# A change to a kernel

A Trainium2 kernel in raw Bass. Each change is traced through the code before it is run; then its result is given, and at the end why.

## The inputs

From the reference program:

~~~python
D_MODEL = 1024
BATCH = 1
SEQ = 512
DEPTH = 1
MIX_WIDTH = D_MODEL
SSM_WIDTH = MIX_WIDTH // 2
SSM_GROUP = 16
SSM_GROUPS = SSM_WIDTH // SSM_GROUP
SSM_STATE = 64
ATTN_WIDTH = MIX_WIDTH - SSM_WIDTH
HEAD_DIM = 64
N_Q_HEADS = ATTN_WIDTH // HEAD_DIM
N_KV_HEADS = 2
Q_PER_KV = N_Q_HEADS // N_KV_HEADS
KV_WIDTH = N_KV_HEADS * HEAD_DIM
IN_WIDTH = SSM_WIDTH + ATTN_WIDTH + 2 * KV_WIDTH
WINDOW = 128
BLOCK = 128
ROPE_DIM = HEAD_DIM // 4
ROPE_THETA = 500000.0
D_FF = -(-8 * D_MODEL // (3 * 256)) * 256
NORM_EPS = 1e-6
DT_MIN = 1e-3
DT_MAX = 1e-1
MASK_VALUE = -1e30
DEPTH_2 = 2
N_MIXERS = 2
N_ATTN_LAYERS = (DEPTH_2 + 1) // 2
N_HGRN_LAYERS = DEPTH_2 // 2
ATTN_HEAD_DIM = 64
ATTN_HEADS = D_MODEL // ATTN_HEAD_DIM
DILATED_PATTERNS = ((128, 1), (512, 4), (2048, 16))
N_GROUPS = len(DILATED_PATTERNS)
ROPE_THETA_2 = 10000.0
HGRN_EXPAND = 128
HGRN_HEADS = D_MODEL // HGRN_EXPAND
HGRN_DK = HGRN_EXPAND
HGRN_DV = D_MODEL // HGRN_HEADS
HGRN_CHUNK = 64
def setup_inputs(seed=0):
    out = dict(first_inputs(seed))
    for name, value in second_inputs(seed + 1).items():
        if name != "x":
            out[name + "_2"] = value
    return out
def setup_inputs(seed=0):
    import zlib
    import numpy as np
    out = dict(_drawn_inputs(seed))
    spreads = {}
    factors = {'ssm_lambda_re': 200.0,
     'b_glu': 5.164,
     'attn_sinks': 7.005,
     'hgrn_norm_g_2': 67.866,
     'lb_logits_2': 8.0,
     'ssm_lambda_im': 35.104,
     'ssm_log_dt': 40.856,
     'ssm_b_re': 48.376,
     'ssm_b_im': 48.768,
     'ssm_c_re': 48.768,
     'ssm_c_im': 48.928}
    for name, (base, spread) in spreads.items():
        noise = np.random.default_rng([zlib.crc32(name.encode()), seed]).standard_normal(out[name].shape)
        drawn = base * np.exp(spread * noise) if base else spread * noise
        out[name] = __import__('jax').numpy.asarray(drawn.astype(out[name].dtype))
    for name, factor in factors.items():
        out[name] = (out[name] * factor).astype(out[name].dtype)
    return out
~~~

## The kernel

This version passes the check below. Parts that the changes do not touch are left out, as marked.

~~~python
from contextlib import ExitStack
import numpy as np
import concourse.bass as bass
from concourse import mybir
P = 128
T = 512
D = 1024
DC = D // P
TB = T // P
CLASSES = 4
assert CLASSES == TB
HALF = 512
N_PAIR = 16
GW = 32
STEP = 4
CHUNKS = T // STEP
# ... lines 17 to 25 left out
SLAB = 2048
# ... lines 27 to 43 left out
        self.before = before
# ... lines 45 to 49 left out
def plan():
    rows = [("w_in", 5, 8, [2] * 5), ("w_glu", 4, 4, [2, 2]), ("w_out", 4, 8, [2, 2])]
# ... lines 52 to 70 left out
GAIN_AT = dict(zip(GAINS, np.cumsum([0] + GAIN_COLS[:-1]).tolist()))
N_GAIN = sum(GAIN_COLS)
def build(nc, w, x_in, gains_in, lam_in, sink_in, bc_in, c_in, pos_in, iota_in, const_in, freq_in, mask_in, rope2_in,
# ... lines 74 to 78 left out
    KB = 1024
# ... lines 80 to 82 left out
    XH_AT = WL_AT + 16 * KB
    XL_AT = XH_AT + 16 * KB
    H_AT = XL_AT + 16 * KB
    Y_AT = H_AT + 16 * KB
    BIG_AT = Y_AT + 16 * KB
    EX_AT = BIG_AT + 64 * KB
    used = [EX_AT]
    def at(name, offset, shape, dt=f32):
        return nc.alloc_sbuf_tensor_at(name, [P] + list(shape), dt, offset=offset)
    where = {}
    def extra(name, shape, dt=f32):
        size = int(np.prod(shape)) * (2 if dt == bf16 else 4)
        where[name] = used[0]
        used[0] += (size + 31) // 32 * 32
        return at(name, where[name], shape, dt)
# ... lines 98 to 104 left out
    hid_hi = at("hid_hi", BIG_AT, [16, T], f32r)
    hid_lo = at("hid_lo", BIG_AT + 32 * KB, [16, T], f32r)
    x_raw = at("x_raw", Y_AT, [DC, T])
    u = at("u", Y_AT, [4, STEP, CHUNKS])
    q1 = at("q1", Y_AT + 8 * KB, [4, T])
    o1_tok = at("o1_tok", BIG_AT + 16 * KB, [TB, HALF])
    mask_raw = at("mask_raw", H_AT, [6 * P])
    bc = at("bc", H_AT + 12 * KB, [4, N_PAIR, 16])
    ab_re = at("ab_re", BIG_AT, [STEP, N_PAIR, GW])
    ab_neg = at("ab_neg", BIG_AT + 8 * KB, [STEP, N_PAIR, GW])
    ca_re = at("ca_re", BIG_AT + 16 * KB, [STEP, N_PAIR, GW])
    ca_im = at("ca_im", BIG_AT + 24 * KB, [STEP, N_PAIR, GW])
    lw = at("lw", BIG_AT + 32 * KB, [2, STEP, 4, P])
    ang_low = at("ang_low", BIG_AT + 32 * KB, [N_PAIR, CHUNKS])
    ab_part = at("ab_part", BIG_AT + 32 * KB, [4, STEP, N_PAIR, 16])
    cos_c = at("cos_c", BIG_AT + 48 * KB, [N_PAIR, CHUNKS])
    sin_c = at("sin_c", BIG_AT + 56 * KB, [N_PAIR, CHUNKS])
    sq1 = at("sq1", XH_AT + 8 * KB, [4, T])
    s_re = at("s_re", XH_AT, [N_PAIR, CHUNKS])
    v_re = at("v_re", XH_AT + 8 * KB, [N_PAIR, CHUNKS])
    s_im = at("s_im", XL_AT, [N_PAIR, CHUNKS])
    v_im = at("v_im", XL_AT + 8 * KB, [N_PAIR, CHUNKS])
    k_tau = at("k_tau", H_AT, [4, STEP, P])
    k1 = at("k1", H_AT + 8 * KB, [T])
    v1 = at("v1", H_AT + 10 * KB, [T])
    v1_tok = at("v1_tok", H_AT + 12 * KB, [TB, P])
    rot1 = at("rot1", BIG_AT, [2, T])
    p1 = at("p1", BIG_AT + 4 * KB, [4, 4 * P])
    p1_t = at("p1_t", BIG_AT + 12 * KB, [2, 4 * P])
    qkv = at("qkv", BIG_AT, [2, PAIR_TILES, T])
    v_tok = at("v_tok", BIG_AT + 36 * KB, [2, GROUPS, TB, P])
    p2 = at("p2", BIG_AT + 48 * KB, [2, 4 * P])
    p2_t = at("p2_t", BIG_AT + 52 * KB, [2, 4 * P])
    o_near = at("o_near", BIG_AT + 56 * KB, [2, TB, 64])
    o_class = at("o_class", BIG_AT + 58 * KB, [2, 2, CLASSES, 66])
    o2_tok = at("o2_tok", Y_AT, [TB, D])
    hg_q = at("hg_q", BIG_AT, [2, T])
    hg_s = at("hg_s", BIG_AT + 4 * KB, [2, T])
    hg_k = at("hg_k", BIG_AT + 8 * KB, [2, T])
    hg_v = at("hg_v", BIG_AT + 12 * KB, [2, T])
    f_cum = at("f_cum", BIG_AT + 16 * KB, [2, T])
    q_dec = at("q_dec", BIG_AT + 20 * KB, [2, T])
    k_dec = at("k_dec", BIG_AT + 24 * KB, [2, T])
    hg_o = at("hg_o", BIG_AT + 32 * KB, [HG_HEADS, T])
    xo_lo = at("xo_lo", BIG_AT + 32 * KB, [HG_HEADS, T], f32r)
    xo_hi = at("xo_hi", BIG_AT + 48 * KB, [HG_HEADS, T], f32r)
# ... lines 151 to 155 left out
    ident, swap1, ones = (consts[:, n, :] for n in range(3))
# ... lines 157 to 162 left out
    lam = extra("lam", [3, N_PAIR])
    par = extra("par", [28, N_PAIR])
    power = extra("power", [2, STEP + 1, N_PAIR])
    gin = extra("gin", [2, STEP, N_PAIR])
    iota = extra("iota", [CHUNKS])
# ... lines 168 to 171 left out
    root = extra("root", [T])
    rstd = extra("rstd", [T])
    by_token = extra("by_token", [4, TB])
    tmp = extra("tmp", [4, T])
    c_re = extra("c_re", [N_PAIR, GW])
    c_im = extra("c_im", [N_PAIR, GW])
    assert used[0] <= nc.sbuf_usable_end, used[0] - nc.sbuf_usable_end
    ca_part = [at("ca_part0", where["sq"], [STEP, N_PAIR, 16]), at("ca_part1", where["tmp"] + 4 * KB, [STEP, N_PAIR, 16]),
# ... lines 180 to 185 stand in the diff
    run_mask = at("run_mask", where["rope_c"], [T])
    stat = at("stat", where["c_im"], [4, 16])
    half_glu = at("half_glu", where["c_im"] + 256, [4])[:, :]
    near_max = at("near_max", where["c_im"] + 512, [2, 2, TB])
    near_sum = at("near_sum", where["c_im"] + 576, [2, 2, TB])
    mix = at("mix", where["c_im"] + 640, [5, 2 * TB])
    o_far = at("o_far", where["root"], [2, TB, 66])
    rope_cc = at("rope_cc", where["sq"], [T])
    rope_sc = at("rope_sc", where["sq"] + 2 * KB, [T])
    lbp = at("lbp", where["c_im"] + 256, [6, HG_HEADS])
    start_mask = at("start_mask", where["rope_s"], [T])
    state = at("state", where["tmp"] + 2 * KB, [8, P])
    acc, acc_sq = tmp[:, 0, :], tmp[:, 1, :]
    m1, m2, m_class = masks[:, 0:256], masks[:, 256:512], masks[:, 512:768]
    def gain(name, c):
        return gains[:, GAIN_AT[name] + c:GAIN_AT[name] + c + 1]
    def to_classes(bank):
        return bank.rearrange("p (u r) -> p r u", r=CLASSES)
    def by_phase(bank):
        return bank.rearrange("p (c l) -> p l c", l=STEP)
    def in_classes(tile):
        return tile.rearrange("p (r u) -> p r u", r=CLASSES)
    def chunk(buf, c):
        if isinstance(c, int):
            return buf[:, c, :]
        return buf[:, ds(c, 1), :].rearrange("p a t -> p (a t)")
    ps = nc.alloc_psum_tensor("ps", [P, 8, T], f32)
    SUM, MEAN, ROW = 7, 6, 6
    O_LAST = 4
    SPREAD_MEAN = 4
    SPREAD = {"pre_mix": SUM, "ssm": 3, "post_mix": 5, "pre_ffn": 4, "post_ffn": 5,
# ... lines 217 to 219 left out
    def counts(rows):
        at_, n = {}, 0
        for name, c in rows:
            at_[name] = n
            n += c
        return at_
    XB = counts([("w_in", 8), ("w_glu", 4), ("w_out", 8), ("gate_up", 8), ("attn_in", 8), ("attn_out", 8),
# ... lines 227 to 244 left out
    PR = {name: k for k, name in enumerate(
        ["lr", "dt", "z", "k", "f", "e", "two_k", "em1", "mag", "th", "r", "r_turn", "r_hi", "r_lo", "sin", "sin_half",
         "c1", "am1", "ai", "den", "nr", "ni", "fr", "fi", "t0", "t1", "mag2", "mag4"])}
    def sem(name):
        return nc.alloc_semaphore(name)
# ... lines 250 to 256 left out
    xlo_ready = sem("xlo_ready")
# ... lines 258 to 279 left out
    consts_ready = sem("consts_ready")
# ... lines 281 to 285 left out
    sines_ready = sem("sines_ready")
    rope_ang = sem("rope_ang")
    rope_ready = sem("rope_ready")
    pads_zero = sem("pads_zero")
    ab_ready, ca_ready = sem("ab_ready"), sem("ca_ready")
    lw_done, lw_ready = sem("lw_done"), sem("lw_ready")
    kt_done, kt_ready, kt_zero = sem("kt_done"), sem("kt_ready"), sem("kt_zero")
    angle_ready, table_ready = sem("angle_ready"), sem("table_ready")
# ... lines 294 to 299 stand in the diff
    vt1_done, vt1_ready = sem("vt1_done"), sem("vt1_ready")
    kr1_swap, kr1_ready = sem("kr1_swap"), sem("kr1_ready")
    qr1_swap, qr1_ready = sem("qr1_swap"), sem("qr1_ready")
    s1_done = sem("s1_done")
    max1_ready = sem("max1_ready")
    p1_ready = sem("p1_ready")
    p1t_done, p1t_ready = sem("p1t_done"), sem("p1t_ready")
    o1_done, o1_ready = sem("o1_done"), sem("o1_ready")
# ... lines 308 to 363 left out
    def next_width(st, c):
        own = c < len(st.body) - 1 or st.trips > 1
        after = [s for s in STAGES.values() if s.before is st] if c == len(st.body) - 1 else []
# ... lines 367 to 377 left out
    def run(eng, st, body):
        if st.trips == 1:
            body(0, False)
        elif st is LAST:
# ... lines 382 to 387 left out
    with nc.Block() as block:
# ... lines 389 to 418 left out
            for c in range(DC):
                sp.wait_ge(result_ready, c + 1)
                sp.dma_start(out[:, c, :], h[:, c, :]).then_inc(out_done, 16)
            sp.wait_ge(out_done, 16 * DC)
        @block.gpsimd
        def _(pool):
            for pads in (ab_re, ab_neg, ca_re, ca_im):
                last = pool.memset(pads[:, :, :, :], 0.0)
# ... lines 427 to 432 stand in the diff
                    last = pool.tensor_tensor(acc_sq if c else acc, y[:, c, :], y[:, c, :], ALU.mult)
                    if c:
                        pool.drain()
                        last = pool.tensor_tensor(acc, acc, acc_sq, ALU.add)
                    if c < DC - 2:
                        pool.drain()
                last.then_inc(acc_ready, 1)
            def send(pa, old):
# ... lines 441 to 443 left out
                pool.sem_inc(sums_sent, 1)
# ... lines 445 to 454 left out
        def _(pe):
# ... lines 456 to 474 left out
            def bank_read(st, t):
                before = st.before
                if before is None:
# ... lines 478 to 529 left out
            def out_chunk(st, xs, c, k):
                slot = (st.slab0 + c) % 2
                pe.wait_ge(xlo_ready, XB[st.name] + k + 1)
# ... lines 533 to 544 left out
            def dense(name, operand=None, xs=None, hid=None, beside=None, begun=0):
                st = STAGES[name]
                if name in PAIRED:
                    read_out(st.before, st)
                    first_pair(st, xlo_ready, XB[operand], beside)
# ... lines 550 to 553 left out
                if operand or hid is not None:
                    first_slab(st, xs, hid_ready if hid is not None else xlo_ready,
                               hid if hid is not None else XB[operand], None, range(begun, st.kc))
# ... lines 557 to 566 left out
            def sum_chunk(name, n, c):
# ... lines 568 to 571 left out
                token_sum(SUM, sq[:, j % 2, :], c == 0, c == n - 1).then_inc(sq_used, 1)
# ... lines 573 to 577 left out
            def spread(bank, column):
                for b in range(TB):
                    last = pe.transpose(ps[:, bank, b * P:(b + 1) * P], column[:, b:b + 1].to_broadcast([P, P]), ident)
# ... lines 581 to 584 left out
            def row_sum(name, k):
# ... lines 586 to 588 left out
                pe.matmul(ps[:, SUM, :], ones, sq[:, (SB[name] + k) % 2, :], start=k == 0, stop=k == DC - 1).then_inc(sq_used, 1)
            def turn_row(nth):
                pe.wait_ge(row_ready, nth)
                for b in range(TB):
                    last = pe.matmul(ps[:, ROW, b:b + 1], root[0:1, b * P:(b + 1) * P], one[0:1, :], start=b == 0, stop=True,
                                     skip_group_check=True)
                last.then_inc(row_turned, 1)
            def acc_sum(name):
                pe.wait_ge(root_ready, SK[name])
                pe.wait_ge(acc_ready, ACC[name] + 1)
                token_sum(SUM, acc, True, False)
                pe.wait_ge(sq_ready, SB[name] + 1)
                token_sum(SUM, sq[:, SB[name] % 2, :], False, True).then_inc(sq_used, 1)
                spread_rstd(name)
            def turn_input(part):
                j, n = divmod(part, 2)
                if part == 0:
                    pe.wait_ge(ab_ready, 1)
                if j:
                    pe.wait_ge(lw_ready, 2 * j + n - 1)
                ab = (ab_re, ab_neg)[n]
                for i in range(4):
                    last = pe.transpose(ps[:, 2 + n, i * P:(i + 1) * P],
# ... lines 612 to 624 stand in the diff
                pe.wait_ge(wlo_ready, st.slab0 + c + 1)
                for m in range(2):
                    t = 2 * c + m
                    if t >= len(W_IN_BANKS):
                        pe.wait_ge(tile_free["dve"], t + 1 - len(W_IN_BANKS))
                    o = ps[:, W_IN_BANKS[t % len(W_IN_BANKS)], :]
                    for k in range(st.kc):
                        a, nth = (m * st.kc + k) * P, m * st.kc + k
                        if c == 1 and nth == 3:
                            spread_rstd("pre_mix")
                        if c == 4 and TURN_FROM <= nth < TURN_FROM + 2 * STEP:
# ... lines 636 to 640 left out
            pe.wait_ge(consts_ready, 16)
            st = STAGES["w_in"]
            first_slab(st, None, xlo_ready, XB["w_in"], lambda k: sum_chunk("pre_mix", DC, k))
            for c in range(1, 5):
                w_in_slab(c)
            def ssm_in(bt):
                if bt:
                    pe.wait_ge(bu_free, bt)
                for ii in range(2):
                    i = 2 * bt + ii
                    for n in range(2):
                        for l in range(STEP):
                            for q in range(4):
                                rows, at_ = slice(GW * q, GW * q + GW), 2 * P * n + P * ii
                                last = pe.matmul(ps[:, 2 + q, at_:at_ + P], lw[rows, n, l, i, :], u[rows, i, l, :],
                                                 start=l == 0, stop=l == STEP - 1)
                last.then_inc(bu_done, 1)
            def ssm_direct(i):
                if i >= 2:
                    pe.wait_ge(pre_gelu, i - 1)
                for tau in range(STEP):
                    pe.matmul(ps[:, (6, SUM)[i % 2], P * tau:T], k_tau[:, i, tau, :],
                              u[:, i, 0:STEP - tau, :].rearrange("p l c -> p (l c)"), start=tau == 0, stop=False,
                              skip_group_check=True)
            def ssm_out(i):
                for l in range(STEP):
                    for ca, v in ((ca_re, v_re), (ca_im, v_im)):
                        for q in range(4):
                            last = pe.matmul(ps[GW * q:GW * q + GW, (6, SUM)[i % 2], P * l + 1:P * l + P],
                                             ca[:, l, 4 * i + q, :], v[:, 4 * i + q, 0:CHUNKS - 1], start=False,
                                             stop=l == STEP - 1 and ca is ca_im, skip_group_check=True)
                last.then_inc(yssm_done, 1)
            def turn_tokens1():
# ... lines 674 to 677 left out
                for b in range(TB):
                    last = pe.transpose(ps[:, 0, b * P:(b + 1) * P], v1[:, b * P:(b + 1) * P], ident)
                last.then_inc(vt1_done, 1)
            pe.wait_ge(lw_ready, 2 * STEP)
            pe.wait_ge(tile_free["dve"], STAGES["w_in"].tiles - 2)
            ssm_in(0)
            direct_weights()
            pe.wait_ge(kt_ready, 1)
            pe.wait_ge(root_ready, SK["pre_mix"] + 1)
            ssm_direct(0)
            ssm_direct(1)
            ssm_in(1)
# ... lines 690 to 695 stand in the diff
                    ssm_out(2 * bt + ii)
                if bt == 0:
                    turn_tokens1()
            pe.wait_ge(mask_ready, 1)
            pe.wait_ge(vt1_ready, 1)
            pe.wait_ge(kr1_ready, 1)
            glu_st = STAGES["w_glu"]
# ... lines 703 to 712 left out
            def turn1(s):
                i, hh, b, n = STEPS1[s]
                pe.wait_ge(p1_ready, s + 1)
                if s == 0:
                    pe.wait_ge(pre_gelu, 4)
                if s >= 2:
                    pe.wait_ge(p1t_ready, s - 1)
                for m in range(2):
                    for j in range(n):
                        last = pe.transpose(ps[:, (5, SUM)[s % 2], (m * n + j) * P:(m * n + j + 1) * P],
                                            p1[:, s % 4, (2 * m + j) * P:(2 * m + j + 1) * P], ident)
                last.then_inc(p1t_done, 1)
            def glu_part(s):
                for unit in range(GLU_FROM[s], GLU_FROM[s + 1]):
                    t, k = divmod(unit, glu_st.kc)
                    slot = (glu_st.slab0 + t // 2) % 2
                    if unit == 0:
                        pe.wait_ge(xlo_ready, XB["w_glu"] + glu_st.kc)
# ... lines 731 to 748 left out
            def values1(s):
# ... lines 750 to 753 left out
                for m in range(2):
                    for j in range(n):
                        last = pe.matmul(ps[:, 6, 64 * m:64 * m + 64], p1_t[:, s % 2, (m * n + j) * P:(m * n + j + 1) * P],
                                         v1_tok[:, b + 1 - n + j, 64 * hh:64 * hh + 64], start=j == 0, stop=j == n - 1)
# ... lines 758 to 772 left out
            first_slab(STAGES["w_out"], None, xlo_ready, XB["w_out"], chunks=range(2))
            pe.wait_ge(o1_scaled, TB)
            for c in range(4):
                for b in range(TB):
                    last = pe.transpose(ps[:, 4 + c, b * P:(b + 1) * P], o1_tok[:, b, c * P:(c + 1) * P], ident)
# ... lines 778 to 795 left out
            def scores2(pa, old, b):
# ... lines 797 to 799 left out
                for hh in range(2):
                    rows = slice(64 * hh, 64 * hh + 64)
                    pe.matmul(ps[:, 2 + hh, 0:near * P], qkv[rows, old, 0, b * P:(b + 1) * P],
                              qkv[rows, old, 1, (b + 1 - near) * P:(b + 1) * P], start=True, stop=True)
                for g in range(1, GROUPS):
                    for hh in range(2):
                        rows = slice(64 * hh, 64 * hh + 64)
                        last = pe.matmul(ps[:, 2 + hh, (1 + g) * P:(2 + g) * P], qkv[rows, old, 3 * g, b * P:(b + 1) * P],
# ... lines 808 to 868 left out
            def turn_output(c, bank):
                if c == 0:
                    pe.wait_ge(vtok_ready, 3 * HEAD_PAIRS)
                elif c < DC - 1:
                    pe.wait_ge(xlo_ready, XB["attn_out"] + c)
# ... lines 874 to 902 left out
            def dense_normed(name, part, layer, xs=None, hid=None, operand=None, begun=0):
# ... lines 904 to 911 left out
                for t in range(4 if paired else st.body[0], DC):
# ... lines 913 to 923 left out
                    for k in range(st.kc):
                        if (t, k) == shift_point:
                            pe.wait_ge(root_ready, SK[mean])
                            pe.wait_ge(y_ready, out + 1)
                            pe.matmul(ps[:, SUM, :], ones, y[:, 0, :], start=True, stop=True).then_inc(acc_summed, 1)
# ... lines 929 to 943 left out
                token_sum(SUM, sq[:, j % 2, :], False, True).then_inc(sq_used, 1)
# ... lines 945 to 1031 left out
            def first_triple():
                pe.wait_ge(whi_ready, st.slab0 + 1)
                for c, k in TRIPLE_ORDER:
                    slot, js = (st.slab0 + c) % 2, (0, 1) if c == 0 else (2,)
                    if c == 0:
                        pe.wait_ge(xhi_ready, XB["hgrn_in"] + k + 1)
# ... lines 1038 to 1049 left out
                    if c == 0:
                        pe.wait_ge(xlo_ready, XB["hgrn_in"] + k + 1)
# ... lines 1052 to 1071 left out
        def _(act):
            small = [(lam, lam_in), (sink, sink_in), (freq, freq_in),
                     (pos, pos_in), (iota, iota_in), (bc, bc_in), (c_re, c_in[:, 0]), (c_im, c_in[:, 1]),
# ... lines 1075 to 1077 left out
            act.dma_start(consts[:, :, :], const_in).then_inc(consts_ready, 16)
# ... lines 1079 to 1081 left out
            def split_hi(st, c, i, unready=False):
# ... lines 1083 to 1088 left out
                act.activation(w_hi[:, slot, 0:width], raw[:, slot, 0:width], ACT.Copy).then_inc(whi_ready, 1)
            def part_hi(event, c, src, scale=1.0):
                act.activation(chunk(x_hi, c), src, ACT.Copy, scale=scale).then_inc(xhi_ready, 1)
# ... lines 1092 to 1096 left out
            def take_root(name, n, width, e=0):
# ... lines 1098 to 1101 left out
                act.activation(root4, ps[:, SUM, 0:TB], ACT.Sqrt, bias=eps[:, e:e + 1], scale=1.0 / width) \
                   .then_inc(root_ready, 1)
            act.wait_ge(raw_ready[0], 16)
            act.activation(w_hi[:, 0, :], raw[:, 0, :], ACT.Copy).then_inc(whi_ready, 1)
            act.wait_ge(gains_ready, 16)
            for c in range(DC):
                if c % 4 == 0:
                    act.wait_ge(x_ready[c // 4], 16)
                part_hi("w_in", c, x_raw[:, c, :], gain("g_pre_mix", c))
# ... lines 1111 to 1118 left out
            act.activation(par[:, PR["sin"], :], par[:, PR["r"], :], ACT.Sin)
            act.activation(par[:, PR["sin_half"], :], par[:, PR["r"], :], ACT.Sin, scale=0.5).then_inc(sines_ready, 1)
            def sin_cos(co, si, angle, unit):
                act.activation(co, angle, ACT.Abs, scale=unit)
                act.activation(si, angle, ACT.Sin, scale=unit)
                act.drain()
# ... lines 1125 to 1127 left out
            act.activation(masks[:, :], mask_raw[:, :], ACT.Copy)
            act.activation(ident_b[:, :], ident, ACT.Copy).then_inc(mask_ready, 1)
            split_hi(w_in, 2, 0)
            act.wait_ge(angle_ready, 1)
            sin_cos(cos_c[:, :, :], sin_c[:, :, :], sin_c[:, :, :], 2 * PI_IN).then_inc(table_ready, 1)
            split_hi(w_in, 3, 0)
            split_hi(w_in, 4, 0)
            for j in range(STEP):
                for n, sign in enumerate((1.0, -1.0)):
                    act.wait_ge(lw_done, 2 * j + n + 1)
                    act.activation(lw[:, n, STEP - 1 - j, :, :].rearrange("p a c -> p (a c)"), ps[:, 2 + n, :],
                                   ACT.Copy, scale=sign).then_inc(lw_ready, 1)
            act.wait_ge(kt_zero, 1)
            act.wait_ge(kt_done, 1)
            for q in range(4):
                rows = slice(GW * q, GW * q + GW)
# ... lines 1144 to 1156 stand in the diff
            def gate(c, i):
                act.wait_ge(tile_done, st.tile0 + 2 * c + 2 + 4 * i)
                act.wait_ge(tile_free["dve"], st.free0 + 2 * c - 2 + 4 * i)
                act.wait_ge(gains_ready, 16)
                act.activation(tmp[:, c, :], ps[:, GLU_BANKS[2 * c + 1], :], ACT.Tanh, bias=half_glu[:, 2 * i + c:2 * i + c + 1],
                               scale=0.5)
                act.drain()
                act.activation(tmp[:, c, :], tmp[:, c, :], ACT.Copy, bias=0.5, scale=0.5).then_inc(gate_ready, 1)
# ... lines 1165 to 1167 left out
            act.activation(half_glu, gains[:, GAIN_AT["b_glu"] + 4:GAIN_AT["b_glu"] + 8], ACT.Copy, scale=0.5)
            act.drain()
# ... lines 1170 to 1185 left out
            def row_square(b):
                act.wait_ge(o1_ready, 13 + b)
                act.drain()
# ... lines 1189 to 1197 left out
            act.drain()
# ... lines 1199 to 1205 left out
            for c in range(4):
                act.wait_ge(o1t_done, c + 1)
                part_hi("w_out", 4 + c, ps[:, 4 + c, :], gain("g_attn", c))
# ... lines 1209 to 1230 left out
            for c in range(DC):
                act.wait_ge(y_ready, YB["res_mix"] + c + 1)
                part_hi("gate_up", c, h[:, c, :], gain("g_pre_ffn", c))
                square("pre_ffn", c, h[:, c, :])
            act.wait_ge(sq_used, SB["pre_ffn"] + DC)
            act.activation(root[0:1, :], ps[0:1, SUM, :], ACT.Copy).then_inc(row_ready, 1)
# ... lines 1237 to 1239 left out
            for n in range(2):
                def gated(st, c, i, n=n):
# ... lines 1242 to 1247 left out
                    act.activation(chunk(hid_hi, k), tmp[:, 3, :], ACT.Copy).then_inc(hid_half, 1)
# ... lines 1249 to 1260 left out
            def attention(p, sub, i, project, attend):
                old, pa = 1 - sub, p - 1
                for j in range(10):
                    if first(p) and j == 0:
                        split_hi(st, 1, 0)
                    if project and j <= 8 and j % 2 == 0 and not (first(p) and j <= 2):
# ... lines 1267 to 1270 left out
                        act.activation(w_hi[:, n0 % 2, :], raw[:, n0 % 2, :], ACT.Copy).then_inc(whi_ready, 1)
# ... lines 1272 to 1293 left out
                    if project and j <= 8:
# ... lines 1295 to 1299 left out
                        if j % 3 != 2:
# ... lines 1301 to 1304 left out
                            for a in range(4):
                                to, at_ = 32 * a, 32 * (a ^ 1)
# ... lines 1307 to 1314 left out
            def value_out(p, sub, t):
                act.wait_ge(vt2_done, 3 * p + t // 3 + 1)
                act.activation(v_tok[:, sub, t // 3, :, :].rearrange("p a c -> p (a c)"), ps[:, 7, :],
                               ACT.Copy).then_inc(vtok_ready, 1)
# ... lines 1319 to 1332 left out
            def hidden(key):
                def body(st, c, i):
                    for m in range(2):
# ... lines 1336 to 1340 left out
                        act.drain()
                        act.activation(chunk(hid_hi, k), tmp[:, t % 2, :], ACT.Square).then_inc(hid_half, 1)
                return body
            def flat_trips(st, body):
                paired = st.name in OUT_PAIRED
                if paired:
# ... lines 1347 to 1349 left out
                    for half, done in enumerate((half_hi, whi_ready)):
                        cols = slice(SLAB // 2 * half, SLAB // 2 * half + SLAB // 2)
                        act.activation(w_hi[:, slot, cols], raw[:, slot, cols], ACT.Copy).then_inc(done, 1)
# ... lines 1353 to 1359 left out
            def normed_out(name, layer, part):
# ... lines 1361 to 1363 left out
                def body(c, i):
                    for m in range(st.body[c]):
                        t = st.cum[c] + m + st.cum[-1] * i
                        if t == shift:
                            act.wait_ge(acc_summed, nth + 1)
                            act.activation(root[:, :], ps[:, SUM, :], ACT.Copy, scale=1.0 / P).then_inc(root_ready, 1)
# ... lines 1370 to 1397 left out
            def split_next(hd, par, i, n):
# ... lines 1399 to 1403 left out
                act.activation(w_hi[:, slot, 0:width], raw[:, slot, 0:width], ACT.Copy).then_inc(whi_ready, 1)
# ... lines 1405 to 1412 left out
            def step(hd, par, i, project, attend):
# ... lines 1414 to 1434 left out
                if attend:
                    act.wait_ge(oh_done, a + 1)
                    act.activation(sq[:, 0, :], ps[:, SUM if project else O_LAST, :], ACT.Square).then_inc(sq_ready, 1)
                if project:
                    act.wait_ge(tile_done, st.tile0 + 3 * hd + 3)
                    act.activation(hg_v[:, par, :], banks[2], ACT.Copy).then_inc(tile_free["act"], 1)
# ... lines 1441 to 1445 left out
            def head_hi(hd):
                act.wait_ge(oh_ready, hd + 1)
                act.activation(chunk(xo_hi, hd), chunk(hg_o, hd), ACT.Copy).then_inc(xhi_ready, 1)
# ... lines 1449 to 1459 left out
        def _(dve):
            tt, ts, stt, settle = dve.tensor_tensor, dve.tensor_scalar, dve.scalar_tensor_tensor, dve.drain
# ... lines 1462 to 1468 left out
            def second_lo(name, half):
                n0 = STAGES[name].slab0 + 1
                slot = n0 % 2
                cols = slice(SLAB // 2 * half, SLAB // 2 * half + SLAB // 2)
# ... lines 1473 to 1476 left out
            def next_lo(st, half):
                slot, cols = st.slab0 % 2, slice(SLAB // 2 * half, SLAB // 2 * half + SLAB // 2)
# ... lines 1479 to 1482 left out
            def part_lo(event, c, src):
                dve.wait_ge(xhi_ready, XB[event] + c + 1)
                tt(chunk(x_lo, c), src, chunk(x_hi, c).bitcast(f32), ALU.subtract).then_inc(xlo_ready, 1)
            def part_lo_gain(event, c, src, scale):
                dve.wait_ge(xhi_ready, XB[event] + c + 1)
                stt(x_lo[:, c, :], src, scale, x_hi[:, c, :].bitcast(f32), ALU.mult, ALU.subtract).then_inc(xlo_ready, 1)
# ... lines 1489 to 1500 left out
            tt(w_lo[:, 0, :], raw[:, 0, :], w_hi[:, 0, :].bitcast(f32), ALU.subtract).then_inc(wlo_ready, 1)
# ... lines 1502 to 1541 left out
            stt(col("em1"), col("two_k"), -1.0, col("t0"), ALU.add, ALU.add)
            ts(col("k"), col("th"), float(1 / TWO_PI), ROUND, ALU.mult, ALU.add)
            settle()
            ts(col("mag"), col("em1"), 1.0, None, ALU.add)
            ts(col("k"), col("k"), ROUND, None, ALU.subtract)
# ... lines 1547 to 1549 left out
            ts(col("r"), col("r"), PI_IN, -PI_IN, ALU.min, ALU.max)
            settle()
            ts(col("r_turn"), col("r"), float(1 / TWO_PI), None, ALU.mult).then_inc(turn_ready, 1)
            settle()
            ts(col("t1"), col("r_turn"), 65536.0, ROUND, ALU.mult, ALU.add)
            dve.tensor_copy(col("r_lo"), col("r"))
            settle()
            ts(col("r_hi"), col("t1"), ROUND, 1 / 65536.0, ALU.subtract, ALU.mult)
            settle()
            reduce_turns(col("r_lo"), col("r_hi"), 0)
            ts(col("r_lo"), col("r_lo"), float(1 / TWO_PI), None, ALU.mult).then_inc(turn_ready, 1)
            dve.tensor_copy(tmp[:, 1, :], pos[:, :])
            settle()
            ts(tmp[:, 1, :], tmp[:, 1, :], freq[:, 0:1], None, ALU.mult)
            settle()
            ts(tmp[:, 0, :], tmp[:, 1, :], float(1 / TWO_PI), ROUND, ALU.mult, ALU.add)
            settle()
            ts(tmp[:, 0, :], tmp[:, 0, :], ROUND, None, ALU.subtract)
            settle()
            reduce_turns(tmp[:, 1, :], tmp[:, 0, :], 0)
            ts(tmp[:, 1, :], tmp[:, 1, :], PI_IN, -PI_IN, ALU.min, ALU.max).then_inc(rope_ang, 1)
            def input_powers():
                dve.wait_ge(sines_ready, 1)
                tt(col("c1"), col("sin_half"), col("sin_half"), ALU.mult)
                tt(col("ai"), col("mag"), col("sin"), ALU.mult)
                settle()
                stt(col("c1"), col("c1"), -2.0, col("mag"), ALU.mult, ALU.mult)
# ... lines 1577 to 1590 left out
                tt(col("ni"), col("ni"), col("t0"), ALU.subtract)
# ... lines 1592 to 1598 left out
                ts(power[:, 0, 1, :], col("am1"), 1.0, None, ALU.add)
# ... lines 1600 to 1606 left out
                tt(power[:, 0, 2, :], col("t0"), col("t1"), ALU.subtract)
                ts(power[:, 1, 2, :], col("den"), 2.0, None, ALU.mult)
# ... lines 1609 to 1611 left out
                product(gin[:, 0, :, :], gin[:, 1, :, :], (power[:, 0, 0:STEP, :], power[:, 1, 0:STEP, :]),
                        col("fr"), col("fi"), STEP)
            def product(out_re, out_im, many, one_re, one_im, n):
                parts = [tmp[:, 2, 64 * k:64 * k + n * N_PAIR].rearrange("p (j a) -> p j a", j=n) for k in range(4)]
                one_re, one_im = (one.unsqueeze(1).to_broadcast([P, n, N_PAIR]) for one in (one_re, one_im))
# ... lines 1617 to 1621 left out
                tt(out_re, parts[0], parts[1], ALU.subtract)
                tt(out_im, parts[2], parts[3], ALU.add)
                settle()
            def by_power(table):
                return table.unsqueeze(3).to_broadcast([P, STEP, N_PAIR, 16])
            def each_power(n):
                return bc[:, n, :, :].unsqueeze(1).to_broadcast([P, STEP, N_PAIR, 16])
            def input_matrix():
# ... lines 1630 to 1634 left out
                for g in range(2):
                    rows, cols = slice(64 * g, 64 * g + 64), slice(16 * g, 16 * g + 16)
                    tt(ab_re[rows, :, :, cols], ab_part[rows, 0], ab_part[rows, 1], ALU.subtract)
                    last = stt(ab_neg[rows, :, :, cols], ab_part[rows, 2], -1.0, ab_part[rows, 3], ALU.mult, ALU.subtract)
                settle()
                dve.sem_inc(ab_ready, 1)
            def output_matrix():
                p_re, p_im = by_power(power[:, 0, 1:STEP + 1]), by_power(power[:, 1, 1:STEP + 1])
                dve.wait_ge(rope_ready, 1)
                tt(ca_part[0][:, :, :, :], p_re, each_power(0), ALU.mult)
                tt(ca_part[1][:, :, :, :], p_im, each_power(1), ALU.mult)
                tt(ca_part[2][:, :, :, :], p_im, each_power(0), ALU.mult)
                settle()
                for g in range(2):
                    rows, cols = slice(64 * g, 64 * g + 64), slice(16 * g, 16 * g + 16)
                    tt(ca_re[rows, :, :, cols], ca_part[0][rows], ca_part[1][rows], ALU.subtract)
                settle()
                tt(ca_part[0][:, :, :, :], p_re, each_power(1), ALU.mult)
# ... lines 1653 to 1659 stand in the diff
            r_hi, r_lo, r_turn = (col(n).unsqueeze(2).to_broadcast([P, N_PAIR, CHUNKS]) for n in ("r_hi", "r_lo", "r_turn"))
            ang, turns, low = sin_c[:, :, :], cos_c[:, :, :], ang_low[:, :, :]
            def angles_begin():
                tt(turns, steps, r_turn, ALU.mult)
                tt(ang, steps, r_hi, ALU.mult)
                settle()
                ts(turns, turns, ROUND, None, ALU.add)
                tt(low, steps, r_lo, ALU.mult)
                settle()
            def angles_end():
                stt(turns, turns, ROUND, ang, ALU.subtract, ALU.subtract)
                settle()
                tt(ang, low, turns, ALU.subtract)
                settle()
                ts(ang, ang, 0.5, -0.5, ALU.min, ALU.max).then_inc(angle_ready, 1)
# ... lines 1675 to 1677 left out
            def take(t):
                dve.wait_ge(tile_done, t + 1)
                bank = ps[:, W_IN_BANKS[t % len(W_IN_BANKS)], :]
                if t < 4:
                    tt(u[:, t, :, :], by_phase(bank), by_phase(rstd[:, :]), ALU.mult).then_inc(tile_free["dve"], 1)
# ... lines 1683 to 1694 left out
            input_powers()
            take(4)
            take(5)
            split_lo(st, 3, 0)
            input_matrix()
            take(6)
            take(7)
            split_lo(st, 4, 0)
# ... lines 1703 to 1716 stand in the diff
                some = slice(8 * bt, 8 * bt + 8)
                re, im = (ps[:, 2:6, 2 * P * n:2 * P * n + 2 * P].rearrange("p q (s c) -> p q s c", s=2) for n in range(2))
                cos, sin, out_re, out_im, more_re, more_im = (
                    buf.rearrange("p (s q) c -> p q s c", s=2) for buf in
                    (cos_c[:, some, :], sin_c[:, some, :], v_re[:, some, :], v_im[:, some, :], part_re[:, :, :], part_im[:, :, :]))
                dve.wait_ge(table_ready, 1)
                dve.wait_ge(bu_done, bt + 1)
                tt(out_re, re, cos, ALU.mult)
                tt(more_re, im, sin, ALU.mult)
                tt(out_im, im, cos, ALU.mult)
                tt(more_im, re, sin, ALU.mult).then_inc(bu_free, 1)
                settle()
                tt(out_re, out_re, more_re, ALU.add)
                tt(out_im, out_im, more_im, ALU.subtract)
                settle()
                for pr in range(8 * bt, 8 * bt + 8):
                    mag = par[:, PR["mag4"], pr:pr + 1].to_broadcast([P, CHUNKS])
# ... lines 1734 to 1739 stand in the diff
                    flat(buf[:, some, :]) for buf in (cos_c, sin_c, s_re, s_im, v_re, v_im))
# ... lines 1741 to 1751 stand in the diff
            demodulate(0)
            modulate(1)
            demodulate(1)
            def rotate1(tile, bank, n):
                tt(rot1[:, n % 2, :], ps[:, bank, :], rope_s[:, :], ALU.mult)
                tt(tile, tile, rope_c[:, :], ALU.mult)
                settle()
                return tt(tile, tile, rot1[:, n % 2, :], ALU.add)
# ... lines 1760 to 1776 stand in the diff
                at_ = GAIN_AT["b_glu"] + 2 * i + c
                stt(y[:, 2 * i + c, :], ps[:, GLU_BANKS[2 * c], :], gains[:, at_:at_ + 1], tmp[:, c, :], ALU.add,
                    ALU.mult).then_inc(tile_free["dve"], 2)
                settle()
                dve.sem_inc(y_ready, 1)
            def maximum1(s):
                i, hh, b, n = STEPS1[s]
# ... lines 1784 to 1789 left out
                stt(st_[:, 2:4], st_[:, 0:2], 0.125, sinks, ALU.mult, ALU.max)
                settle()
                ts(st_[:, 4:6], st_[:, 2:4], -1.0, None, ALU.mult)
                tt(st_[:, 6:8], sinks, st_[:, 2:4], ALU.subtract).then_inc(max1_ready, 1)
            def scale1(s):
# ... lines 1795 to 1801 left out
                for m in range(2):
                    at_ = 256 * i + 128 * m + 64 * hh
                    last = ts(o1_tok[:, b, at_:at_ + 64], ps[:, 6, 64 * m:64 * m + 64], st_[:, 12 + m:13 + m], None, ALU.mult)
# ... lines 1805 to 1807 left out
            part_lo("w_glu", 3, tmp[:, 3, :])
            rotate_q1(2)
            for s in range(16):
# ... lines 1811 to 1814 left out
                dve.tensor_copy(p1_t[:, s % 2, 0:2 * n * P], ps[:, (5, SUM)[s % 2], 0:2 * n * P]).then_inc(p1t_ready, 1)
# ... lines 1816 to 1827 left out
            def merge(c):
                stt(y[:, c, :], y[:, c, :], gain("g_ssm", c), scale, ALU.mult, ALU.mult).then_inc(merge_ready, 1)
# ... lines 1830 to 1836 left out
            for b in range(TB):
                ts(o1_tok[:, b, :], o1_tok[:, b, :], rstd4[:, b:b + 1], None, ALU.mult).then_inc(o1_scaled, 1)
# ... lines 1839 to 1843 left out
            for c in range(4):
                part_lo_gain("w_out", 4 + c, ps[:, 4 + c, :], gain("g_attn", c))
# ... lines 1846 to 1868 left out
            def keep(t, bank):
                ts(chunk(y, t), bank, 1.0, None, ALU.mult).then_inc(tile_free["dve"], 1)
            def keep_and_tell(t, bank):
                ts(chunk(y, t), bank, 1.0, None, ALU.mult).then_inc(tile_free["dve"], 1)
                settle()
                dve.sem_inc(y_ready, 1)
            def add_and_tell(t, bank):
                tt(chunk(y, t), bank, chunk(y, t), ALU.add).then_inc(tile_free["dve"], 1)
                settle()
                dve.sem_inc(y_ready, 1)
            def residual(t, bank):
                stt(chunk(y, t), chunk(h, t), ALPHA, bank, ALU.mult, ALU.add).then_inc(tile_free["dve"], 1)
            def residual_and_tell(t, bank):
                residual(t, bank)
                settle()
                dve.sem_inc(y_ready, 1)
            def post_norm(name, g, after):
                scale = invert(name)
                for c in range(DC):
                    stt(y[:, c, :], y[:, c, :], gain(g, c), scale, ALU.mult, ALU.mult)
# ... lines 1889 to 1907 left out
            for n in range(2):
                def gated(st, c, i, n=n):
                    k = c + 2 * i
                    for m in range(2):
# ... lines 1912 to 1917 left out
                        if m == 0:
                            dve.sem_inc(gate_scaled, 1)
# ... lines 1920 to 1923 left out
                    tt(chunk(hid_lo, k), tmp[:, 3, :], chunk(hid_hi, k).bitcast(f32), ALU.subtract).then_inc(hid_ready, 1)
# ... lines 1925 to 1928 left out
            def join(pair, sub):
                def flat(buf):
                    return buf.rearrange("p h b -> p (h b)")
# ... lines 1932 to 1942 left out
                tt(mixed, lows, far_max, ALU.subtract).then_inc(mix_half, 1)
# ... lines 1944 to 1963 left out
            def attention(p, sub, i, project, attend):
                old, pa = 1 - sub, p - 1
                for j in range(10):
# ... lines 1967 to 1972 left out
                    if attend and j in (1, 3, 5, 7):
# ... lines 1974 to 1977 left out
                        dve.sem_inc(s2_seen, 1)
# ... lines 1979 to 1985 left out
                        ts(o_class[:, old, :, b, 64], st_[:, 2:4], -0.125, None, ALU.mult).then_inc(max2_ready, 1)
# ... lines 1987 to 2006 left out
                    if project and j >= 1 and (j - 1) % 3 != 2:
# ... lines 2008 to 2012 left out
                        cos, sin = (rope_c, rope_s) if j < 4 else (rope_cc, rope_sc)
# ... lines 2014 to 2038 left out
            def normed_out(name, layer, part):
# ... lines 2040 to 2042 left out
                def third_lo(half):
                    slot, cols = st.slab0 % 2, slice(SLAB // 2 * half, SLAB // 2 * half + SLAB // 2)
# ... lines 2045 to 2062 left out
                def body(c, i):
                    for m in range(st.body[c]):
# ... lines 2065 to 2067 left out
                        if t < shift and part == "mix":
                            stt(y[:, t, :], h[:, t, :], ALPHA, bank, ALU.mult, ALU.add).then_inc(tile_free["dve"], 1)
# ... lines 2070 to 2072 left out
                        dve.sem_inc(y_ready, 1)
# ... lines 2074 to 2087 left out
                        if t == DC - 2:
                            dve.sem_inc(folded, 1)
# ... lines 2090 to 2100 left out
            def layer_norm(layer, part, n, after):
# ... lines 2102 to 2104 left out
                ts(mean4, ps[:, MEAN, 0:TB], 1.0 / D, None, ALU.mult).then_inc(mean4_ready, 1)
# ... lines 2106 to 2109 left out
                stt(var4, ps[:, SUM, 0:TB], 1.0 / D, var4, ALU.mult, ALU.subtract).then_inc(var4_ready, 1)
# ... lines 2111 to 2150 left out
            tt(lbp[:, 3, :], l1, lbp[:, 4, :], ALU.subtract).then_inc(lb_half, 1)
# ... lines 2152 to 2167 left out
            def head_lo(hd):
                dve.wait_ge(xhi_ready, XB["hgrn_out"] + hd + 1)
                tt(chunk(xo_lo, hd), chunk(hg_o, hd), chunk(xo_hi, hd).bitcast(f32), ALU.subtract).then_inc(xlo_ready, 1)
            def finish(a, bank):
                dve.wait_ge(root_ready, SK["head0"] + a + 1)
                dve.reciprocal(rstd[:, :], root[:, :]).then_inc(rstd_ready, 1)
# ... lines 2174 to 2176 left out
            def step(hd, par, project, attend):
# ... lines 2178 to 2196 left out
                if project:
# ... lines 2198 to 2211 left out
                    stt(k_dec[:, par, :], hg_k[:, par, :], rest_, f_run[:, :], ALU.mult, ALU.mult).then_inc(dec_ready, 1)
# ... lines 2213 to 2269 left out
def layout(a):
# ... lines 2271 to 2275 left out
    rows = w_out[HALF:].reshape(2, 4, 64, D).transpose(1, 0, 2, 3).reshape(HALF, D)
# ... lines 2277 to 2321 left out
    b_re, b_im, c_re, c_im = (a["ssm_b_re"][0], a["ssm_b_im"][0], a["ssm_c_re"][0].transpose(0, 2, 1),
# ... lines 2323 to 2339 left out
~~~

## The check

Each version is built for the chip and then run in the instruction-level simulator with its race detector on. The run must end, and the outputs must be finite and agree with the reference within bounds. A version can fail by a data race, a semaphore race, a deadlock, NaN or inf, wrong values, a read of memory that it has not written, or a refusal by the build. The simulator fills memory that was never written with NaN and refuses most reads of bytes that still belong to an earlier tile. The race detector takes semaphore waits and drains, with what follows from them, as order. Queue order serves between TensorE's matmuls and transposes, except in the row-tile case below; on another engine it does not order a compute instruction's write after an earlier compute instruction's read, whatever the distance. It also counts as data races, when nothing orders them, two engines on one PSUM bank and 32-partition quadrant, reads included; two matmuls from different row tiles of one tiling mode into one bank and quadrant; and two Pool instructions in which different Q7 cores both read or both write the same 16 partitions, the cores being counted from each operand's start partition. A wait on an engine's compute instruction covers its earlier compute instructions. Most reads of SBUF or PSUM bytes last written under another tensor's name are refused, padding included.

## Change 1, to the kernel above

~~~diff
--- before.py
+++ after.py
@@ -180,6 +180,8 @@
                at("ca_part2", where["tmp"], [STEP, N_PAIR, 16])]
     part_re = at("part_re", where["tmp"], [N_PAIR // 2, CHUNKS])
     part_im = at("part_im", where["tmp"] + 4 * KB, [N_PAIR // 2, CHUNKS])
+    pool_part = at("pool_part", BIG_AT + 8 * KB, [N_PAIR // 2, CHUNKS])
+    d_diag = at("d_diag", where["root"], [4, P])
     pos = at("pos", where["tmp"], [T], i32)
     swapped = at("swapped", where["tmp"] + 2 * KB, [2, T])
     a_mask = at("a_mask", where["c_re"], [T])
@@ -294,6 +296,8 @@
     bu_done = sem("bu_done")
     bu_free = sem("bu_free")
     v_ready = sem("v_ready")
+    scanned, v_im_ready = sem("scanned"), sem("v_im_ready")
+    diag_ready = sem("diag_ready")
     yssm_done = sem("yssm_done")
     pre_gelu = sem("pre_gelu")
     gate_ready = sem("gate_ready")
@@ -427,6 +431,16 @@
             last.then_inc(pads_zero, 1)
             pool.wait_ge(mask_ready, 1)
             pool.memset(k_tau[:, :, :, :], 0.0).then_inc(kt_zero, 1)
+            def flat(buf):
+                return buf.rearrange("p a c -> p (a c)")
+            cos, sin, re, im, out_im = (flat(buf[:, 0:8, :]) for buf in (cos_c, sin_c, s_re, s_im, v_im))
+            more_im = flat(pool_part[:, :, :])
+            pool.wait_ge(kt_done, 1)
+            pool.wait_ge(scanned, 1)
+            pool.tensor_tensor(out_im, im, cos, ALU.mult)
+            pool.tensor_tensor(more_im, re, sin, ALU.mult)
+            pool.drain()
+            pool.tensor_tensor(out_im, out_im, more_im, ALU.add).then_inc(v_im_ready, 1)
             def accumulate(name, event):
                 for c in range(DC - 1):
                     pool.wait_ge(y_ready, YB[event] + c + 1)
@@ -612,13 +626,18 @@
                                         ab[:, j, 4 * i:4 * i + 4, :].rearrange("p a c -> p (a c)"), ident)
                 last.then_inc(lw_done, 1)
             def direct_weights():
+                pe.wait_ge(diag_ready, 1)
                 for i in range(4):
                     for tau in range(STEP):
+                        at_ = GW * (STEP * i + tau)
                         for ab, cc in ((ab_re, c_re), (ab_neg, c_im)):
                             for q in range(4):
-                                at_ = GW * (STEP * i + tau)
                                 last = pe.matmul(ps[GW * q:GW * q + GW, 6, at_:at_ + GW], ab[:, tau, 4 * i + q, :],
-                                                 cc[:, 4 * i + q, :], start=cc is c_re, stop=cc is c_im)
+                                                 cc[:, 4 * i + q, :], start=cc is c_re, stop=cc is c_im and tau > 0)
+                        if tau == 0:
+                            for q in range(4):
+                                last = pe.matmul(ps[GW * q:GW * q + GW, 6, at_:at_ + GW], ident[:, GW * q:GW * q + GW],
+                                                 d_diag[:, i, GW * q:GW * q + GW], start=False, stop=True)
                 last.then_inc(kt_done, 1)
             def w_in_slab(c):
                 slot = (st.slab0 + c) % 2
@@ -690,6 +709,8 @@
             pe.wait_ge(ca_ready, 1)
             for bt in range(BATCHES):
                 pe.wait_ge(v_ready, bt + 1)
+                if bt == 0:
+                    pe.wait_ge(v_im_ready, 1)
                 for ii in range(2):
                     if bt:
                         ssm_direct(2 * bt + ii)
@@ -1144,13 +1165,18 @@
                 last = act.activation(k_tau[rows, :, :, rows],
                                       ps[rows, 6, :].rearrange("p (i j c) -> p i j c", i=4, j=STEP), ACT.Copy)
             last.then_inc(kt_ready, 1)
-            act.wait_ge(vt1_done, 1)
-            act.activation(v1_tok[:, :, :].rearrange("p a c -> p (a c)"), ps[:, 0, :], ACT.Copy).then_inc(vt1_ready, 1)
             for i in range(4):
-                act.wait_ge(pre_gelu, i + 1)
-                if i >= 2:
+                if i == 2:
+                    act.wait_ge(vt1_done, 1)
+                    act.activation(v1_tok[:, :, :].rearrange("p a c -> p (a c)"), ps[:, 0, :], ACT.Copy).then_inc(vt1_ready, 1)
+                act.wait_ge(yssm_done, i + 1)
+                if i < 2:
+                    act.wait_ge(v_ready, 2)
+                else:
                     act.wait_ge(xlo_ready, XB["w_glu"] + i - 1)
-                act.activation(tmp[:, 2 + i % 2, :], tmp[:, i % 2, :], ACT.Gelu_apprx_tanh)
+                act.activation(tmp[:, 2 + i % 2, :].rearrange("p (c l) -> p l c", l=STEP),
+                               ps[:, (6, SUM)[i % 2], :].rearrange("p (l c) -> p l c", l=STEP), ACT.Gelu_apprx_tanh) \
+                   .then_inc(pre_gelu, 1)
                 act.drain()
                 part_hi("w_glu", i, tmp[:, 2 + i % 2, :])
             st = STAGES["w_glu"]
@@ -1653,7 +1679,7 @@
                 settle()
                 for g in range(2):
                     rows, cols = slice(64 * g, 64 * g + 64), slice(16 * g, 16 * g + 16)
-                    tt(ca_im[rows, :, :, cols], ca_part[0][rows], ca_part[2][rows], ALU.add)
+                    stt(ca_im[rows, :, :, cols], ca_part[0][rows], -1.0, ca_part[2][rows], ALU.mult, ALU.subtract)
                 settle()
                 dve.sem_inc(ca_ready, 1)
             steps = iota[:, :].unsqueeze(1).to_broadcast([P, N_PAIR, CHUNKS])
@@ -1703,14 +1729,11 @@
             output_matrix()
             take(8)
             take(9)
+            dve.wait_ge(consts_ready, 16)
+            for c in range(4):
+                last = ts(d_diag[:, c, :], ident, gain("d", c), None, ALU.mult)
+            last.then_inc(diag_ready, 1)
             settle()
-            def ssm_chunk(c):
-                dve.wait_ge(yssm_done, c + 1)
-                if c >= 2:
-                    dve.wait_ge(xlo_ready, XB["w_glu"] + c - 1)
-                stt(by_phase(tmp[:, c % 2, :]), u[:, c, :, :], gain("d", c),
-                    ps[:, (6, SUM)[c % 2], :].rearrange("p (l c) -> p l c", l=STEP), ALU.mult, ALU.add) \
-                    .then_inc(pre_gelu, 1)
             def flat(buf):
                 return buf.rearrange("p a c -> p (a c)")
             def modulate(bt):
@@ -1734,6 +1757,7 @@
                     for v, s in ((v_re, s_re), (v_im, s_im)):
                         dve.tensor_tensor_scan(s[:, pr, :], mag, v[:, pr, :], 0.0, ALU.mult, ALU.add)
                 settle()
+                dve.sem_inc(scanned, 1)
             def demodulate(bt):
                 some = slice(8 * bt, 8 * bt + 8)
                 cos, sin, re, im, out_re, out_im = (
@@ -1741,11 +1765,13 @@
                 more_re, more_im = flat(part_re[:, :, :]), flat(part_im[:, :, :])
                 tt(out_re, re, cos, ALU.mult)
                 tt(more_re, im, sin, ALU.mult)
-                tt(out_im, im, cos, ALU.mult)
-                tt(more_im, re, sin, ALU.mult)
-                settle()
+                if bt:
+                    tt(out_im, im, cos, ALU.mult)
+                    tt(more_im, re, sin, ALU.mult)
+                settle()
+                if bt:
+                    tt(out_im, out_im, more_im, ALU.add)
                 tt(out_re, out_re, more_re, ALU.subtract)
-                stt(out_im, out_im, -1.0, more_im, ALU.mult, ALU.subtract)
                 settle()
                 dve.sem_inc(v_ready, 1)
             modulate(0)
@@ -1760,17 +1786,13 @@
             def rotate_q1(c):
                 dve.wait_ge(qr1_swap, c + 1)
                 rotate1(q1[:, c, :], Q1_BANKS[c], c).then_inc(qr1_ready, 1)
-            ssm_chunk(0)
-            ssm_chunk(1)
             dve.wait_ge(kr1_swap, 1)
             rotate1(k1[:, :], 3, 1).then_inc(kr1_ready, 1)
             rotate_q1(0)
             part_lo("w_glu", 0, tmp[:, 2, :])
             part_lo("w_glu", 1, tmp[:, 3, :])
-            ssm_chunk(2)
             rotate_q1(1)
             part_lo("w_glu", 2, tmp[:, 2, :])
-            ssm_chunk(3)
             glu_st = STAGES["w_glu"]
             def glu(c, i):
                 dve.wait_ge(gate_ready, c + 1 + 2 * i)
~~~

### Trace

1. The hunks in order.
   - Allocation: `pool_part` at BIG+8K, [8,128] f32, 4 KB. `d_diag` at `where["root"]`, [4,128] f32, 2 KB.
   - Semaphores `scanned`, `v_im_ready`, `diag_ready` are added.
   - Pool: three tensor_tensor instructions form the imaginary demodulation of batch 0.
   - PE `direct_weights`: waits `diag_ready` and adds one identity × `d_diag` matmul per quadrant at tau 0, bank 6.
   - PE, before batch 0 of `ssm_out`: waits `v_im_ready`.
   - ACT: gelu reads banks 6 and SUM directly and increments `pre_gelu`. The `v1_tok` copy moves to i == 2.
   - DVE `output_matrix`: `ca_im` is negated.
   - DVE: writes `d_diag`; `ssm_chunk` is removed.
   - DVE `modulate` increments `scanned`. `demodulate(0)` handles only the real part and the sign of `out_im` flips. The four `ssm_chunk` calls go.

2. Does `pool_part` destroy live bytes? BIG+8K..12K is the first half of `ab_neg`, read by PE in `turn_input` and `direct_weights`. Pool executes `pool.wait_ge(kt_done, 1)` before writing. `kt_done` sits on the last matmul of i=3, tau=3, a c_im one. The Trainium skill ("TensorE: Matmul & The Clock Gate") says matmuls start and complete in program order, so all earlier reads of `ab_neg` are over. Pool's own memset and DVE's fills of `ab_neg` precede those reads through `ab_ready`. Closed.

3. Who writes BIG+8K..12K next? `p1` spans BIG+4K..12K, so slots 2 and 3 overlap `pool_part`; `rot1` ends at +4K and `p1_t` starts at +12K. `p1` is filled after the ACT gelu section. ACT has then passed `act.wait_ge(yssm_done, i + 1)`, and PE reached that increment only after `pe.wait_ge(v_im_ready, 1)`, which sits on Pool's last read of `pool_part`. Ordered.

4. Pool's inputs. `scanned` reaches 1 after the settle behind modulate(0)'s scans, so s_re[0:8] and s_im[0:8] are complete and the scan's reads of v_im[0:8] are finished. DVE waited `table_ready`, so the cos and sin tables are covered too. Pool writes v_im[0:8]; modulate(1) writes v_im[8:16] and s_*[8:16], which are disjoint. demodulate(0) no longer touches v_im, and it shares only reads with Pool. `pool.drain()` separates the two products from the add, and every operand is f32 in SBUF on all 128 partitions, so each core keeps its own lanes. The later second increment of `scanned` cannot alter a wait for 1 from the same ordered producer.

5. Are s_re and s_im overwritten while Pool reads? x_hi chunks 0 and 1 are XH 0..4K = s_re[0:8]. ACT writes them after `yssm_done`, hence after `v_im_ready`, and after `v_ready` 2. Chunks 2 and 3 cover batch 1, also closed by `v_ready` 2. DVE writes x_lo chunks only after `xhi_ready`, which follows the same ACT waits.

6. Signs. Old: v_im = −(im·cos) − re·sin, with ca_im = part0 + part2. New: v_im = im·cos + re·sin, with ca_im = −part0 − part2. The products are equal. Batch 1 on DVE: `if bt:` gives both products, a settle, then an add without the minus, consistent with Pool. `out_im` and `out_re` land in separate buffers, and a settle precedes the `v_ready` increment.

7. PSUM bits in bank 6. For i=0, tau=0, at_=0: four c_re matmuls with start, one per quadrant; four c_im with start False; then four diagonal matmuls with start False. The next start in a quadrant comes at tau=1, at_=32. No clear falls between c_re and the diagonal in one quadrant, so the bits of columns 0..31 are still set and the addition holds. For i=3, tau=0, at_=384: the same. A later start clears bits, not data. All have K=128 rows, so no differing row tiles arise. At tau=0 the stop falls on the diagonal matmul.

8. Diagonal value. Out[m,n] = Σ_k ident[k,32q+m]·ident[k,32q+n]·d[k] = d[32q+m] at m=n. ACT copies it into k_tau[rows, i, 0, rows], and ssm_direct multiplies it by u[:, i]. With tau=0 this spans all T columns and adds d·u exactly once; larger tau has no diagonal term. This equals the removed `stt` of `ssm_chunk`.

9. `d_diag` bytes. Sizes match: 4·128·4 = 2048 = T·4. DVE writes all four rows after `consts_ready`. The gains are already loaded, since ACT's `gains_ready` wait precedes the `xhi_ready` increments of w_in that DVE uses. Whether `root` is touched in pre_mix lies partly in omitted lines. The rstd it would serve was already consumed by take(0..9), and the shown later uses write `root` first. PE reads `d_diag` after `diag_ready`, which is on the fourth write and covers the earlier three. ACT's later writes to `root` follow its `kt_done` wait.

10. Could `diag_ready` deadlock? PE waits for it after ssm_in(0), when all ten w_in tiles are issued. DVE needs tile_done 9 and 10 for take(8) and take(9), plus `rope_ready`, none behind `direct_weights`. `modulate(0)` needs bu_done 1, issued before the wait. Pool needs `kt_done` and `scanned`, neither of which needs v_im. No cycle.

11. ACT loop by hand. i=0: yssm_done 1 and v_ready 2. v_ready 2 needs bu_done 2, and PE issues ssm_in(1) before the `ssm_out` loop. Gelu writes tmp[:,2], which is part_im's first half; i=1 writes the second. v_ready 2 closes DVE's reads of it. PE's ssm_direct(2) waits pre_gelu 1 and ssm_direct(3) waits 2, so banks 6 and SUM are rewritten only after ACT has read them. i=2: vt1_done comes at the end of PE's bt=0 pass, before any need for pre_gelu 3; then yssm_done 3 and xlo_ready +1. i=3: yssm_done 4, xlo_ready +2. PE waits `vt1_ready` only after the loop, for which ACT needs just i=0 and i=1 done. No cycle appears.

12. Write after read on tmp[:,2] at i=2: ACT's part_hi 0 and DVE's part_lo 0 both read it. xlo_ready +1 covers both, because DVE had waited `xhi_ready`. i=3 does the same with +2. RAW between gelu and part_hi has `act.drain()`. The gelu layout maps l·128+c to 4c+l, the same as `by_phase`; the PSUM read is fp32 and the output SBUF.

13. Waits removed with `ssm_chunk` on DVE: yssm_done 1..4, and xlo_ready +1 and +2 for chunks 2 and 3. What relied on them? rot1 overwrites ab_re, whose last PE read precedes bu_done 2, waited in modulate(1). `rotate1` still waits `kr1_swap` and `qr1_swap`; the emission point of those is in omitted lines, but kr1_swap must precede PE's shown wait on kr1_ready. Reuse of rot1[1] by q1(1) has q1(0)'s settle after k1's add. y over u comes behind the gates, after yssm_done 4 through ACT. `turn1` waits pre_gelu 4, now an ACT read of SUM, and its producer needs less of DVE than before.

14. No fault found. The riskiest new access is Pool's write of `pool_part` over `ab_neg` and its later reuse by `p1`, closed by `pool.wait_ge(kt_done, 1)` and `pe.wait_ge(v_im_ready, 1)`. Residual risk is in the omitted users of `root` and the swap banks. The forecast is that the check passes.

Verdict before the run: it passes the check (chance of passing: 88 in 100).

### Result

The version passed the check. It also gave the right result on a Trainium2 chip.

## Why change 1 passed

A near version failed with a semaphore race:

~~~text
SemaphoreRace: DVE (I-10381) increments semaphore 158:v_im_ready from 1 to 2 and is not ordered after PE (I-1537)'s wait for it >= 1, which can be met by Pool (I-784) (incremented it to 1) and also by this update: on hardware the wait may pass after either.
~~~

From that version to this one:

~~~diff
--- before.py
+++ after.py
@@ -710,5 +710,6 @@
             for bt in range(BATCHES):
                 pe.wait_ge(v_ready, bt + 1)
-                pe.wait_ge(v_im_ready, bt + 1)
+                if bt == 0:
+                    pe.wait_ge(v_im_ready, 1)
                 for ii in range(2):
                     if bt:
@@ -1770,7 +1771,8 @@
                 settle()
                 if bt:
-                    tt(out_im, out_im, more_im, ALU.add).then_inc(v_im_ready, 1)
-                tt(out_re, out_re, more_re, ALU.subtract).then_inc(v_ready, 1)
-                settle()
+                    tt(out_im, out_im, more_im, ALU.add)
+                tt(out_re, out_re, more_re, ALU.subtract)
+                settle()
+                dve.sem_inc(v_ready, 1)
             modulate(0)
             demodulate(0)
~~~

The handover to PE is where it could most easily break. After the change, `v_im` for batch 0 comes from Pool and for batch 1 from DVE, while `v_re` comes from DVE in both.

The near version let both engines increment `v_im_ready`: Pool on its final add, and DVE in `demodulate(1)` with `tt(out_im, out_im, more_im, ALU.add).then_inc(v_im_ready, 1)`. Nothing ordered DVE's increment after PE's first wait. The message says so: PE's wait for `>= 1` can be met by Pool (I-784) and also by DVE (I-10381). The rule comes from that message: a wait must not be open to a different engine's increment that is ordered neither after it nor after the increments it counts.

Here Pool is the only incrementer of `v_im_ready`, and PE waits `pe.wait_ge(v_im_ready, 1)` only under `if bt == 0:`. Batch 1's imaginary part travels on `v_ready`. DVE alone raises that, by `dve.sem_inc(v_ready, 1)` after a `settle()` that covers both the add into `out_im` and the subtract into `out_re`.

The data side holds too. Pool starts after `pool.wait_ge(kt_done, 1)`, which ends the reads of `ab_neg` under `pool_part`, and after `scanned`. ACT's and DVE's later writes over `s_re`, `s_im` and `pool_part` follow `yssm_done`, which comes after PE's wait on `v_im_ready`.

The trace in hindsight. Steps 2 to 5 decided the outcome: they give Pool's reads and writes an order through `kt_done`, `scanned` and `v_im_ready`. Step 4 applied the single-producer argument to `scanned` only. No step lists who increments `v_im_ready`, the semaphore on which the near version failed; Pool's add is its one increment here. Step 3 (when `p1` is filled), step 9 (earlier use of `root`, the wait for the gains) and step 13 (where `kr1_swap` and `qr1_swap` are raised) rested partly on left-out lines. The result settles those doubts for this version in the simulator, and the chip run gave the right result.

To carry over. When work on one buffer is split between two engines by batch, list every incrementer of the semaphore that reports it. If a second engine's increment is ordered neither after the first wait nor after the increments that wait counts, give each engine its own semaphore.
